# A change to a kernel

A Trainium2 kernel in Tile. Each change is traced through the code before it is run; then its result is given, and at the end why.

## The inputs

From the reference program:

~~~python
D_MODEL = 1024
BATCH = 1
SEQ = 512
DEPTH = 1
DEC_BATCH = 8
DEC_SEQ = 8
PAST_LEN = 4096
PAGE_SIZE = 128
N_META = 16
D_POOL = D_MODEL
POOL_WINDOWS = (2, 4, 8, 16)
N_POOL_GROUPS = len(POOL_WINDOWS)
POOL_GROUP_DIM = D_POOL // N_POOL_GROUPS
POOL_BUF = max(POOL_WINDOWS) - 1
D_INNER = 2 * D_MODEL
SSD_HEAD_DIM = 64
SSD_HEADS = D_INNER // SSD_HEAD_DIM
SSD_GROUPS = 4
HEADS_PER_GROUP = SSD_HEADS // SSD_GROUPS
D_STATE = 128
CONV_WIDTH = 4
CONV_DIM = D_INNER + 2 * SSD_GROUPS * D_STATE
CHUNK = 128
D_FF = 2816
FFN_CONV_WIDTH = 3
EPS = 1e-6
OFF_U = 0
OFF_Z = OFF_U + D_POOL
OFF_XBC = OFF_Z + D_INNER
OFF_DT = OFF_XBC + CONV_DIM
OFF_GA = OFF_DT + SSD_HEADS
OFF_GB = OFF_GA + D_MODEL
D_IN_TOTAL = OFF_GB + D_MODEL
kernel_name = 'hybrid_pool_ssd_convffn_step'
_first_inputs = setup_inputs
_narrow_inputs = setup_inputs
~~~

The reference program's inputs, by name, type and shape:

~~~text
x_prompt: float32 [1, 512, 1024]
x_sample: float32 [8, 8, 1024]
state_pool: float32 [1, 8, 15, 1024]
state_conv: float32 [1, 8, 3, 3072]
state_ssm: float32 [1, 8, 32, 64, 128]
state_ffn: float32 [1, 8, 2, 5632]
meta_tokens: float32 [16, 1024]
norm1_w: float32 [1, 1024]
w_in: float32 [1, 1024, 8224]
pool_w: float32 [1, 4, 256, 256]
pool_scale: float32 [1, 1024]
w_pool_out: float32 [1, 1024, 1024]
conv_w: float32 [1, 4, 3072]
conv_b: float32 [1, 3072]
dt_bias: float32 [1, 32]
a_log: float32 [1, 32]
d_skip: float32 [1, 32]
ssd_norm_w: float32 [1, 2048]
w_ssd_out: float32 [1, 2048, 1024]
w_o: float32 [1, 1024, 1024]
norm2_w: float32 [1, 1024]
w_up: float32 [1, 1024, 5632]
ffn_conv_w: float32 [1, 3, 5632]
ffn_conv_b: float32 [1, 5632]
w_down: float32 [1, 2816, 1024]
final_norm_w: float32 [1024]
~~~

## The kernel

This version passes the check below. Parts that the changes do not touch are left out, as marked.

~~~python
from contextlib import ExitStack
import concourse.bass as bass
import concourse.tile as tile
from concourse import mybir
from concourse.masks import make_identity
from concourse._compat import with_exitstack
F32 = mybir.dt.float32
F32R = mybir.dt.float32r
AF = mybir.ActivationFunctionType
ALU = mybir.AluOpType
NMETA, NP, NB, NJ = 16, 512, 8, 8
LP = NMETA + NP
NS = NB * NJ
T = LP + NS
A0 = 14
NA = T - A0
NY = T - NMETA
DM = 1024
KD = DM // 128
OFF_Z, OFF_X, OFF_B, OFF_C, OFF_DT, OFF_GA, OFF_GB = 1024, 3072, 5120, 5632, 6144, 6176, 7200
DFF = 2816
NF = DFF // 128
EPS = 1e-6
FULL = ((0, 296), (296, 592))
ALIVE = ((14, 304), (304, 592))
WBUFS = 2
PXB = 5
GHALF = ((0, 288), (288, 576))
CHUNKS = ((0, 128), (128, 128), (256, 128), (384, 128), (512, 80))
@with_exitstack
def hybrid_step(
    ctx: ExitStack,
    tc: tile.TileContext,
    x_prompt, x_sample, state_pool, state_conv, state_ssm, state_ffn, meta_tokens,
    norm1_w, w_in, pool_w, pool_scale, w_pool_out, conv_w, conv_b, dt_bias, a_log, d_skip,
    ssd_norm_w, w_ssd_out, w_o, norm2_w, w_up, ffn_conv_w, ffn_conv_b, w_down, final_norm_w,
    o_yp, o_ys, o_pp, o_pc, o_ph, o_pf, o_sp, o_sc, o_sh, o_sf,
):
    nc = tc.nc
    V, S, G, PE, DMA = nc.vector, nc.scalar, nc.gpsimd, nc.tensor, nc.sync
    cp = ctx.enter_context(tc.tile_pool(name="cp", bufs=1))
    wp = ctx.enter_context(tc.tile_pool(name="wp", bufs=1))
    ep = ctx.enter_context(tc.tile_pool(name="ep", bufs=1))
    sp = ctx.enter_context(tc.tile_pool(name="sp", bufs=1))
    pp = ctx.enter_context(tc.tile_pool(name="pp", bufs=1, space=bass.MemoryType.PSUM))
    dp = ctx.enter_context(tc.tile_pool(name="dp", bufs=1, space=bass.MemoryType.DRAM))
    count = [0]
    def nm(s):
        count[0] += 1
        return f"{s}{count[0]}"
    def slot(shape, dt=F32):
        return sp.tile(shape, dt, tag="T", bufs=9, name=nm("t"))
    def big(shape, dt=F32):
        return sp.tile(shape, dt, tag="S", bufs=20, name=nm("s"))
    def ext_tile(w=728):
        return ep.tile([128, w], F32, tag="ext", bufs=3, name=nm("ext"))
    def acc_tile(shape=(128, 620)):
        return ep.tile(list(shape), F32, tag="acc", bufs=3, name=nm("acc"))
    def tmp_tile(shape=(128, 512)):
        return ep.tile(list(shape), F32, tag="tmp", bufs=3, name=nm("tmp"))
    def mm_tile():
        return pp.tile([128, 512], F32, tag="mm", bufs=8 - PXB, name=nm("mm"))
    def px_tile():
        return pp.tile([128, 512], F32, tag="px", bufs=PXB, name=nm("px"))
    def f(ap):
        return ap.bitcast(F32)
    raws = {}
    def load_w(src, k0, kb, cols):
        key = (id(src), k0, kb, cols)
        if key not in raws:
            n = sum(w for _, w in cols)
            wr = wp.tile([128, 2048], F32, tag="wr", bufs=2, name=nm("wr"))[:, :kb * n].rearrange("p (k c) -> p k c", k=kb)
            o = 0
            for c, w in cols:
                DMA.dma_start(
                    out=wr[:, :, o:o + w],
                    in_=src[k0 * 128:(k0 + kb) * 128, c:c + w].rearrange("(k p) c -> p k c", p=128),
                )
                o += w
            if len(raws) == 2:
                del raws[next(iter(raws))]
            raws[key] = wr
        return raws[key]
    def split_w(wr, kb, n, spare=None):
        if spare:
            both = spare([128, 4, 128], F32R)
            wh, wl = both[:, 0:2, :], both[:, 2:4, :]
        else:
            wh = wp.tile([128, 8, 128], F32R, tag="wh", bufs=WBUFS, name=nm("wh"))
            wl = wp.tile([128, 8, 128], F32R, tag="wl", bufs=WBUFS, name=nm("wl"))
        S.activation(wh[:, :kb, :n], wr, AF.Copy)
        V.tensor_tensor(wl[:, :kb, :n], wr, f(wh[:, :kb, :n]), ALU.subtract)
        return wh, wl
    def mm3(o, w, k, m, act, a, b, first, last):
        (wh, wl), (hi, lo) = w, act
        PE.matmul(o, wl[:, k, :m], hi[:, a:b], start=first, stop=False)
        PE.matmul(o, wh[:, k, :m], hi[:, a:b], start=False, stop=False)
        PE.matmul(o, wh[:, k, :m], lo[:, a:b], start=False, stop=last)
    pend, due = [], []
    class Unit:
        def __init__(self, raw, at, kbs, acts, halves, post, n=128):
            self.raw, self.at, self.kbs, self.acts, self.halves, self.post, self.n = raw, at, kbs, acts, halves, post, n
            self.ws, self.k_outer, self.new, self.late, self.spare = None, False, mm_tile, False, big
            self.mate, self.mates = None, False
        def split(self):
            if self.ws is None:
                wr = self.raw() if callable(self.raw) else load_w(*self.raw)
                self.ws, k0 = [], 0
                for kb in self.kbs:
                    w = split_w(wr[:, k0:k0 + kb, self.at:self.at + self.n], kb, self.n, self.spare if kb == 2 else None)
                    self.ws += [(w, k) for k in range(kb)]
                    k0 += kb
                self.pss = []
        def product(self, halves=None, piece=None):
            acts, K = self.acts(), len(self.ws)
            if halves is None:
                halves = self.halves
            if not piece:
                self.pss += [self.new() for _ in halves]
            pss = self.pss[-len(halves):]
            cuts = [1] * K if self.k_outer else self.kbs
            k0 = 0
            if piece is not None:
                k0, cuts = sum(cuts[:piece]), cuts[piece:piece + 1]
            for kb in cuts:
                for (a, b), ps in zip(halves, pss):
                    for k in range(k0, k0 + kb):
                        w, i = self.ws[k]
                        mm3(ps[:self.n, :b - a], w, i, self.n, acts[k], a, b, k == 0, k == K - 1)
                k0 += kb
        def finish(self):
            for fn in due:
                fn()
            due.clear()
            now = pend[:]
            pend.clear()
            if self.late:
                due.append(lambda: self.post(self.pss))
            else:
                self.post(self.pss)
            due[:0] = [fn() for fn in now]
    def run(seq, nxt_units=()):
        units = [x for x in seq if isinstance(x, Unit)] + list(nxt_units)[:2]
        for u in units[:2]:
            u.split()
        i = 2
        for x in seq:
            if isinstance(x, Unit):
                if x.mate:
                    x.product(piece=0)
                    x.mate.product(piece=0)
                    x.product(piece=1)
                elif x.mates:
                    x.product(piece=1)
                else:
                    x.product()
                x.finish()
                if i < len(units):
                    units[i].split()
                i += 1
            else:
                x()
    def weave(units, steps):
        out, done = [], 0
        for i, u in enumerate(units):
            out.append(u)
            upto = (len(steps) * (i + 1)) // len(units)
            out += steps[done:upto]
            done = upto
        return out + steps[done:]
    def pairs(n, dt, new=big):
        return [new([128, 2, T], dt) for _ in range(n // 2)]
    def blk(tiles, k):
        return tiles[k // 2][:, k % 2, :]
    def inv_root(v4, tmp, out):
        S.activation(tmp, v4, AF.Sqrt)
        V.reciprocal(out, tmp)
        V.tensor_tensor(out, out, v4, ALU.mult)
        V.tensor_tensor(out, out, tmp, ALU.add)
        V.reciprocal(out, out)
    def load_x(c):
        xt = slot([128, DM])
        if c == 0:
            DMA.dma_start(out=xt[0:16, :], in_=meta_tokens[:, :])
            DMA.dma_start(out=xt[16:128, :], in_=x_prompt[0, 0:112, :])
        elif c < 4:
            DMA.dma_start(out=xt, in_=x_prompt[0, 128 * c - 16:128 * c + 112, :])
        else:
            DMA.dma_start(out=xt[0:16, :], in_=x_prompt[0, 496:512, :])
            DMA.dma_start(out=xt[16:80, :], in_=x_sample.rearrange("b j d -> (b j) d"))
        return xt
    n1r = slot([1, DM])
    DMA.dma_start(out=n1r, in_=norm1_w[0:1, :])
    xts = [load_x(0)]
    n1b = slot([128, DM])
    xts += [load_x(c) for c in range(1, 5)]
    ident = cp.tile([128, 128], F32, name="ident")
    make_identity(nc, ident)
    ones = cp.tile([128, 128], F32, name="ones")
    V.memset(ones, 1.0)
    eps4 = cp.tile([128, 2], F32, name="eps4")
    V.memset(eps4, EPS / 4)
    S.activation(eps4[:, 1:2], eps4[:, 0:1], AF.Sqrt)
    hnh, hnl = pairs(KD, F32R), pairs(KD, F32R)
    nv = cp.tile([128, 3, 8], F32, name="nv")
    POOLED, xin = (2, 4), list(xts)
    def tile_sq(c):
        q = CHUNKS[c][1]
        v, tmp = (nv[:q, i, c:c + 1] for i in range(2))
        S.activation(big([128, DM])[:q, :], xin[c][:q, :], AF.Square, accum_out=v)
        S.activation(tmp, v, AF.Sqrt, scale=0.25 / DM, bias=eps4[:q, 0:1])
    def tile_root(c):
        q = CHUNKS[c][1]
        v, tmp, r = (nv[:q, i, c:c + 1] for i in range(3))
        V.tensor_scalar(v, v, 0.25 / DM, EPS / 4, op0=ALU.mult, op1=ALU.add)
        V.reciprocal(r, tmp)
        V.scalar_tensor_tensor(r, r, v, tmp, op0=ALU.mult, op1=ALU.add)
        V.reciprocal(r, r)
    def tile_weight(c):
        q = CHUNKS[c][1]
        xw = big([128, DM])
        G.tensor_tensor(xw[:q, :], xts[c][:q, :], n1b[:q, :], ALU.mult)
        xts[c] = xw
    def tile_norm(c):
        q = CHUNKS[c][1]
        xt, r = xts[c][:q, :], nv[:q, 2, c:c + 1]
        if c in POOLED:
            S.activation(xt, xt, AF.Copy, scale=r)
        else:
            V.scalar_tensor_tensor(xt, xt, r, n1b[:q, :], op0=ALU.mult, op1=ALU.mult)
    turned = {}
    def tile_turn(c):
        q = CHUNKS[c][1]
        turned[c] = []
        for h in range(4):
            ps = px_tile().rearrange("p (k t) -> p k t", k=4)
            turned[c].append(ps)
            for k in range(2):
                PE.transpose(ps[:, k, :q], xts[c][:q, (2 * h + k) * 128:(2 * h + k + 1) * 128], ident[:q, :q])
    def tile_split(c):
        t0, q = CHUNKS[c]
        for h, ps in enumerate(turned[c]):
            hi, lo = hnh[h][:, :, t0:t0 + q], hnl[h][:, :, t0:t0 + q]
            S.activation(hi, ps[:, 0:2, :q], AF.Copy)
            V.tensor_tensor(lo, ps[:, 0:2, :q], f(hi), ALU.subtract)
    def spread_w():
        for u in range(2):
            ps = mm_tile()
            PE.matmul(ps, ones[0:1, :], n1r[:, 512 * u:512 * u + 512], start=True, stop=True)
            V.tensor_copy(n1b[:, 512 * u:512 * u + 512], ps)
    def warm_up(n):
        ps = mm_tile()
        for _ in range(n):
            PE.matmul(ps[:, 0:128], ones, ones, start=True, stop=True)
    hn = [(blk(hnh, k), blk(hnl, k)) for k in range(KD)]
    def in_units(cols, halves, post, n=128):
        out = []
        for i, c in enumerate(cols):
            if i % 2 == 0:
                two = cols[i:i + 2]
                if len(two) == 2 and two[1] == two[0] + 128:
                    load = ((two[0], 256),)
                else:
                    load = tuple((x, n) for x in two)
            out.append(Unit((w_in_m, 0, KD, load), 128 * (i % 2), [KD], lambda: hn, halves,
                            lambda pss, i=i: post(i, pss), n))
        return out
    def mat_units(src, k0, kbs, wide, acts, halves, post):
        out = []
        for m in range(KD):
            out.append(Unit((src, k0, sum(kbs), ((128 * wide * (m // wide), 128 * wide),)), 128 * (m % wide), kbs,
                            acts, halves, lambda pss, m=m: post(m, pss)))
        return out
    w_in_m, w_po_m, w_so_m, w_o_m, w_up_m, w_dn_m = (w[0] for w in (w_in, w_pool_out, w_ssd_out, w_o, w_up, w_down))
    plT = slot([128, 8, 124])
    prm = cp.tile([128, 8, 4], F32, name="prm")
    scT = cp.tile([128, 24, 29], F32, tag="feat", name="scT")
    rows = []
    def load_params():
        DMA.dma_start(out=o_sp[0, :, 0:7, :], in_=state_pool[0, :, 8:15, :])
        r = big([124, DM])
        DMA.dma_start(out=r[0:120, :], in_=state_pool[0].rearrange("b r c -> (b r) c"))
        DMA.dma_start(out=r[120:121, :], in_=pool_scale[0:1, :])
        DMA.dma_start(out=r[121:122, :], in_=norm2_w[0:1, :])
        DMA.dma_start(out=r[122:124, :], in_=ssd_norm_w[0].rearrange("(r c) -> r c", r=2))
        rows.append(r)
        for q in range(3):
            r = big([29, DM])
            cs = slice(q * DM, (q + 1) * DM)
            DMA.dma_start(out=r[0:24, :], in_=state_conv[0].rearrange("b r c -> (b r) c")[:, cs])
            DMA.dma_start(out=r[24:28, :], in_=conv_w[0, :, cs])
            DMA.dma_start(out=r[28:29, :], in_=conv_b[0:1, cs])
            rows.append(r)
    def params():
        for h in range(2):
            ps = px_tile()[:, :4 * 124].rearrange("p (k r) -> p k r", k=4)
            for k in range(4):
                PE.transpose(ps[:, k, :], rows[0][:, (4 * h + k) * 128:(4 * h + k + 1) * 128], ident[:124, :124])
            S.activation(plT[:, 4 * h:4 * h + 4, :], ps, AF.Copy)
        G.tensor_copy(prm, plT[:, :, 120:124])
        for q in range(3):
            ps = px_tile()[:, :8 * 29].rearrange("p (k r) -> p k r", k=8)
            for k in range(8):
                PE.transpose(ps[:, k, :], rows[1 + q][:, k * 128:(k + 1) * 128], ident[:29, :29])
            S.activation(scT[:, 8 * q:8 * q + 8, :], ps, AF.Copy)
        G.tensor_scalar(scT[:, :, 24:29], scT[:, :, 24:29], 0.5, None, op0=ALU.mult)
    def pscale(k):
        return prm[:, k, 0:1]
    def n2w(k):
        return prm[:, k, 1:2]
    def ssdw(k):
        return prm[:, k % 8, 2 + k // 8:3 + k // 8]
    WD = 224
    TAIL = slice(128, WD)
    hv = cp.tile([32, 2], F32, name="hv")
    for i, src in enumerate((dt_bias, d_skip)):
        DMA.dma_start(out=hv[:, i:i + 1], in_=src[0].rearrange("(h o) -> h o", o=1))
    al = cp.tile([128, 1], F32, name="al")
    for c in range(4):
        DMA.dma_start(out=al[32 * c:32 * c + 32, :], in_=a_log[0].rearrange("(h o) -> h o", o=1))
    cumD = dp.tile([4, 32, 128], F32, name="cumD")
    cumDt = dp.tile([32, 96], F32, name="cumDt")
    ecumD = dp.tile([4, 32, 128], F32, name="ecumD")
    ecumDt = dp.tile([32, 96], F32, name="ecumDt")
    TK = cp.tile([128, 3, 160], F32, name="TK")
    ecp = cp.tile([128, 2, 32], F32, name="ecp")
    spr = cp.tile([128, 304], F32, name="spr")
    el = spr[:, 0:160]
    elS = spr[:, 160:288].rearrange("p (b k) -> p b k", b=8)
    Dq = spr[:, 288:304]
    dd = {}
    def dt_post(i, pss):
        wa, wb = slot([128, 4, WD + 1]), slot([128, 4, WD + 1])
        xb, e, s, s2 = (wa[:, i, :WD] for i in range(4))
        G.memset(xb, 0.0)
        G.tensor_scalar(wa[:, 1, WD:WD + 1], al, -1.0, None, op0=ALU.mult)
        p0, p1 = pss
        for c in range(5):
            o = xb[32 * c:32 * c + 32, 0:128] if c < 4 else xb[0:32, TAIL]
            ps = p0[:32, 128 * c:128 * c + 128] if c < 2 else p1[:32, 128 * c - 256:128 * c - 128] if c < 4 else p1[:32, 240:336]
            V.tensor_scalar(o, ps, hv[:, 0:1], None, op0=ALU.add)
        S.activation(e, xb, AF.Abs)
        ea = wa[:, 1, :]
        S.activation(ea, ea, AF.Exp, scale=-1.0)
        dd.update(wa=wa, wb=wb)
    def dt_chain():
        wa, wb = dd["wa"], dd["wb"]
        xb, e, s, s2 = (wa[:, i, :WD] for i in range(4))
        V.tensor_scalar(s, e, 2.0, None, op0=ALU.add)
        V.reciprocal(s, s)
        V.tensor_tensor(s, s, e, ALU.mult)
        V.tensor_tensor(s2, s, s, ALU.mult)
        p = e
        V.tensor_scalar(p, s2, 1.0 / 15, None, op0=ALU.mult)
        for d in (13, 11, 9, 7, 5, 3):
            V.scalar_tensor_tensor(p, p, 1.0 / d, s2, op0=ALU.add, op1=ALU.mult)
        V.scalar_tensor_tensor(p, p, 1.0, s, op0=ALU.add, op1=ALU.mult)
        V.tensor_scalar(xb, xb, 0.0, None, op0=ALU.max)
        dt, da, cum, ecum = (wb[:, i, :WD] for i in range(4))
        V.scalar_tensor_tensor(dt, p, 2.0, xb, op0=ALU.mult, op1=ALU.add)
# ... lines 361 to 378 left out
        V.tensor_tensor(dtw, dtw, dt, ALU.mult)
        for d, dtl, src in ((cumD, cumDt, cum), (ecumD, ecumDt, ecum)):
            S.dma_start(out=d.rearrange("c h t -> (c h) t"), in_=src[:, 0:128])
            S.dma_start(out=dtl[:, :], in_=src[0:32, TAIL])
        dd.update(dt=dt, cum=cum, ecum=ecum, dtw=dtw)
    def dt_spread():
        dt, cum, ecum, dtw = dd["dt"], dd["cum"], dd["ecum"], dd["dtw"]
        i32 = ident[:32, :32]
        pa, pb = px_tile(), px_tile()
        for i, src in enumerate((cum, dt, dtw)):
            PE.transpose(pa[:, 128 * i:128 * i + 128], src[:, 0:128], ident)
            PE.transpose(pb[:96, 32 * i:32 * i + 32], src[0:32, TAIL], i32)
        S.activation(TK[:, :, 0:128], pa[:, 0:384].rearrange("p (i r) -> p i r", i=3), AF.Copy)
        S.activation(TK[:96, :, 128:160], pb[:96, 0:96].rearrange("p (i r) -> p i r", i=3), AF.Copy)
# ... lines 393 to 397 left out
        G.tensor_copy(ecpad[:, :, :, 0:8], ecum[0:32, 160:WD].rearrange("h (u b j) -> h u b j", u=2, b=4))
        pc = px_tile()
        for u in range(2):
            PE.transpose(pc[:, 32 * u:32 * u + 32], scr[:32, 128 * u:128 * u + 128], i32)
        S.activation(ecp, pc[:, 0:64].rearrange("p (u h) -> p u h", u=2), AF.Copy)
        V.tensor_reduce(par, i32.rearrange("p (k e) -> p e k", e=2), axis=mybir.AxisListType.X, op=ALU.add)
        V.tensor_reduce(half, i32.rearrange("p (k e) -> p k e", e=2), axis=mybir.AxisListType.X, op=ALU.add)
        V.tensor_copy(scr[:32, 256:384].rearrange("p (e k) -> p e k", e=2), par.unsqueeze(2).to_broadcast([32, 2, 64]))
        G.tensor_scalar(dg, ident, ecum[:, 127:128], None, op0=ALU.mult)
# ... lines 407 to 410 left out
        )
        G.tensor_scalar(hrow[:, 160:176], half, hv[:, 1:2], None, op0=ALU.mult)
        pd = px_tile()
        PE.matmul(pd[:, 0:128], ones, dg, start=True, stop=True)
        PE.matmul(pd[:, 128:160], ones[:32, :], hrow[:, 0:32], start=True, stop=True)
        PE.matmul(pd[:, 160:304], scr[:32, 256:384], hrow[:, 32:176], start=True, stop=True)
        S.activation(spr, pd[:, :304], AF.Copy)
    cm = cp.tile([128, 128], F32, name="cm")
    G.memset(cm, 1.0)
    G.affine_select(out=cm, in_=cm, pattern=[[1, 128]], compare_op=ALU.is_ge, fill=0.0, base=0, channel_multiplier=-1)
    tm = cp.tile([96, 96], F32, name="tm")
    G.memset(tm, 1.0)
    G.affine_select(out=tm, in_=tm, pattern=[[1, 96]], compare_op=ALU.is_ge, fill=0.0, base=0, channel_multiplier=-1)
    G.affine_select(out=tm[:, 32:96], in_=tm[:, 32:96], pattern=[[-8, 8], [0, 8]], compare_op=ALU.is_ge, fill=0.0,
                    base=-32, channel_multiplier=1)
    bm = cp.tile([96, 4], F32, name="bm")
    b0 = bm[0:32, :]
    G.memset(b0, 1.0)
    G.affine_select(out=b0, in_=b0, pattern=[[-8, 4]], compare_op=ALU.is_ge, fill=0.0, base=0, channel_multiplier=1)
    G.affine_select(out=b0, in_=b0, pattern=[[8, 4]], compare_op=ALU.is_ge, fill=0.0, base=7, channel_multiplier=-1)
# ... lines 431 to 434 left out
    SEG = 15 + NJ
    W = 15 + LP + NB * SEG
    def u_post(k, pss, halves=FULL):
        p0, p1 = pss
        ext = ext_tile(W + 1)
        smp = ext[:, 15 + LP:W].rearrange("p (b r) -> p b r", b=NB)
        G.memset(ext[:, 0:15], 0.0)
        G.tensor_copy(smp[:, :, 0:15], plT[:, k, 0:120].rearrange("p (b r) -> p b r", b=NB))
        m = halves[0][1]
        S.activation(ext[:, 15:15 + m], p0[:, :m], AF.Copy)
        S.activation(ext[:, 15 + m:543], p1[:, :LP - m], AF.Copy)
        S.activation(smp[:, :, 15:23], p1[:, LP - m:T - m].rearrange("p (b j) -> p b j", b=NB), AF.Copy)
        G.tensor_copy(un[:, k, 0:15], ext[:, 528:543])
        G.tensor_copy(un[:, k, 15:79].rearrange("p (b j) -> p b j", b=NB), smp[:, :, 15:23])
        if k % 2 == 0:
            dh.extend(pairs(2, F32R))
            dl.extend(pairs(2, F32R))
        g = k // 2
        win = 2 << g
        cur, step = ext, 1
        while step < win:
            nxt = ext_tile(W + 1)
            lo = 2 * step - 1
            V.tensor_tensor(nxt[:, lo:W], cur[:, lo:W], cur[:, lo - step:W - step], ALU.add)
            cur, step = nxt, 2 * step
        d = acc_tile()
        V.scalar_tensor_tensor(d[:, A0:LP], cur[:, 15 + A0:15 + LP], 1.0 / win, ext[:, 15 + A0:15 + LP],
                               op0=ALU.mult, op1=ALU.subtract)
        V.scalar_tensor_tensor(
            d[:, LP:T].rearrange("p (b j) -> p b j", b=NB),
            cur[:, 15 + LP:W].rearrange("p (b r) -> p b r", b=NB)[:, :, 15:23], 1.0 / win, smp[:, :, 15:23],
            op0=ALU.mult, op1=ALU.subtract)
        if win == 16:
            V.scalar_tensor_tensor(d[:, 14:15], cur[:, 29:30], 1.0 / 15, ext[:, 29:30], op0=ALU.mult, op1=ALU.subtract)
        S.activation(blk(dh, k)[:, A0:T], d[:, A0:T], AF.Copy)
        V.tensor_tensor(blk(dl, k)[:, A0:T], d[:, A0:T], f(blk(dh, k)[:, A0:T]), ALU.subtract)
    def u_state():
        urow = slot([79, DM])
        for h in range(2):
            ps = px_tile()
            for k in range(4):
                PE.transpose(ps[:79, 128 * k:128 * k + 128], un[:, 4 * h + k, :], ident)
            S.activation(urow[:, 512 * h:512 * h + 512], ps[:79, :], AF.Copy)
        DMA.dma_start(out=o_pp[0, 0], in_=urow[0:15, :])
        for b in range(NB):
            DMA.dma_start(out=o_sp[0, b, 7:15, :], in_=urow[15 + 8 * b:23 + 8 * b, :])
    def pool_post(m, pss):
        if m % 2 == 0:
            plh.extend(pairs(2, F32R))
            pll.extend(pairs(2, F32R))
        for (a, b), ps in zip(ALIVE, pss):
            hi, lo = blk(plh, m)[:, a:b], blk(pll, m)[:, a:b]
            S.activation(hi, ps[:, :b - a], AF.Copy, scale=pscale(m))
            V.scalar_tensor_tensor(lo, ps[:, :b - a], pscale(m), f(hi), op0=ALU.mult, op1=ALU.subtract)
    pool_m = []
    def pool_load():
        for i in range(2):
            t = slot([128, 2, 2, 256])
            for e in range(2):
                DMA.dma_start(out=t[:, e], in_=pool_w[0, 2 * i + e].rearrange("(k p) c -> p k c", p=128))
            pool_m.append(t)
    pool_units = [
        Unit(lambda m=m: pool_m[m // 4][:, m // 2 % 2], 128 * (m % 2), [2],
             lambda g=m // 2: [(blk(dh, 2 * g + i), blk(dl, 2 * g + i)) for i in range(2)], ALIVE,
             lambda pss, m=m: pool_post(m, pss))
        for m in range(KD)
    ]
    for u in pool_units:
        u.spare = slot
    mAD = dp.tile([KD, 128, NA], F32, name="mAD")
    gAD = dp.tile([KD, 128, NA], F32, name="gAD")
    tbD = dp.tile([KD, 128, NA], F32, name="tbD")
    def ga_post(m, pss):
        t = acc_tile()
        for (a, b), ps in zip(ALIVE, pss):
            S.activation(t[:, a - A0:b - A0], ps[:, :b - a], AF.Tanh, scale=0.5)
        DMA.dma_start(out=gAD[m], in_=t[:, :NA])
    def a_post(m, pss):
        t = ext_tile()
        DMA.dma_start(out=t[:, :NA], in_=gAD[m])
        for (a, b), ps in zip(ALIVE, pss):
            v = t[:, a - A0:b - A0]
            V.scalar_tensor_tensor(v, v, 1.0, ps[:, :b - a], op0=ALU.add, op1=ALU.mult)
        DMA.dma_start(out=mAD[m], in_=t[:, :NA])
    def gb_post(m, pss):
        t = acc_tile()
        for (a, b), ps in zip(ALIVE, pss):
            S.activation(t[:, a - A0:b - A0], ps[:, :b - a], AF.Tanh, scale=0.5)
        DMA.dma_start(out=tbD[m], in_=t[:, :NA])
    ncv = []
    xs, bcs = [], []
    def rows_at(dst, R, K, n, kb):
        k0 = kb - kb % n
        m = min(n, K - k0)
        return dst[:, R * k0 + kb - k0:R * (k0 + m):m].rearrange("p (i r) -> p i r", i=9)
    def conv_unit(kb, pss, dst):
# ... lines 531 to 538 left out
        if not ncv:
            ncv.append(big([128, 27 * 24]))
        G.tensor_copy(rows_at(ncv[0], 27, 24, 4, kb),
                      ext[:, 528:627].rearrange("p (i r) -> p i r", i=9)[:, :, 0:3])
# ... lines 543 to 554 left out
    def conv_post(g, i, pss):
        if i == 0:
            bcs.append(big([128, 2, T]))
        if i == 2:
            xs.extend(pairs(4, F32))
        kb = (16 + g, 20 + g, 4 * g, 4 * g + 1, 4 * g + 2, 4 * g + 3)[i]
        conv_unit(kb, pss, bcs[g][:, i, :] if i < 2 else blk(xs, 4 * g + i - 2))
    def conv_units(g):
        cols = [OFF_B + 128 * g, OFF_C + 128 * g] + [OFF_X + 128 * (4 * g + i) for i in range(4)]
        return in_units(cols, FULL, lambda i, pss: conv_post(g, i, pss))
    def rows_out(src, R, K, n, outs):
        for i, k0 in enumerate(range(0, K, n)):
            m = min(n, K - k0)
            if i % 4 == 0:
                ps, rw = px_tile(), slot([R * n, 4, 128])
            cs = slice(128 * (i % 4), 128 * (i % 4) + 128)
            PE.transpose(ps[:R * m, cs], src[:, R * k0:R * (k0 + m)], ident)
            S.activation(rw[:R * m, i % 4], ps[:R * m, cs], AF.Copy)
            for r0, r, out in outs:
                DMA.dma_start(out=out[:, 128 * k0:128 * (k0 + m)].rearrange("r (k c) -> r k c", c=128),
                              in_=rw[r0 * m:(r0 + r) * m, i % 4])
    def conv_states():
        rows_out(ncv[0], 27, 24, 4, ((0, 3, o_pc[0, 0]), (3, 24, o_sc[0].rearrange("b r c -> (b r) c"))))
    def rows_of(state, b, hs):
        return state[0, b, hs].rearrange("h p n -> (h p) n").rearrange("(j q) n -> q j n", q=128)
    def ssd_steps(g):
        hs = slice(8 * g, 8 * g + 8)
        st = {}
        def bt(i):
            return bcs[g][:, i, :]
        def x_(j):
            return blk(xs, 4 * g + j)
        def x2_(i):
            return xs[2 * g + i]
        def begin():
            st["hT"] = cp.tile([128, 512], F32, tag="hT", bufs=2, name=nm("hT"))
        def local(c):
            t0, q = (LP - 32, 96) if c == 4 else CHUNKS[c]
            ts_ = slice(t0, t0 + q)
            B, C = bt(0), bt(1)
            seg = slot([128, 8, 128])
            sg = seg[:q, :, :q]
            src = cumDt[hs, :] if c == 4 else cumD[c, hs, :]
            DMA.dma_start(out=sg, in_=src.unsqueeze(0).to_broadcast([q, 8, q]))
            sums_ = TK[:q, 0, 32 * c + 8 * g:32 * c + 8 * g + 8]
            V.tensor_tensor(sg, sg, sums_.unsqueeze(2).to_broadcast([q, 8, q]), ALU.max)
            for h in range(8):
                S.activation(seg[:q, h, :q], seg[:q, h, :q], AF.Exp, scale=-1.0, bias=sums_[:, h:h + 1])
            psc = px_tile()
            PE.matmul(psc[:q, 0:q], B[:, ts_], C[:, ts_], start=True, stop=True)
            PE.transpose(psc[:q, 128:256], B[:, ts_], ident)
# ... lines 606 to 609 left out
            xb = ep.tile([96, 640], F32, tag="xb", bufs=1, name=nm("xb")) if c == 4 else xp[:, 512:1152]
            S.activation(xb[:q, 512:640], psc[:q, 128:256], AF.Copy)
            psx = px_tile()
            for j in range(4):
                PE.transpose(psx[:q, 128 * j:128 * j + 128], x_(j)[:, ts_], ident)
            for i, o in enumerate((xp[:q, 0:512], xb[:q, 0:512])):
                V.tensor_tensor(o.rearrange("p (h d) -> p h d", h=8), psx[:q, :].rearrange("p (h d) -> p h d", h=8),
                                TK[:q, i + 1, 32 * c + 8 * g:32 * c + 8 * g + 8].unsqueeze(2).to_broadcast([q, 8, 64]),
                                ALU.mult)
            st[c] = seg, xp, xb
        def inside(c):
            t0, q = (LP - 32, 96) if c == 4 else CHUNKS[c]
            seg, xp, _ = st[c]
            skip = LP - 16 - t0 if c == 4 else 0
            psy = px_tile().rearrange("p (j t) -> p j t", j=4)
            for j in range(4):
                for e_ in range(2):
# ... lines 627 to 632 left out
        def decays(c):
            nt = 16 if c == 4 else 128
            ecb = slot([128, 4, 128])
            src = (ecumDt[hs, 16:32] if c == 4 else ecumD[c, hs, :]).rearrange("(j e) t -> e j t", e=2)
            for e_ in range(2):
                DMA.dma_start(out=ecb[64 * e_:64 * e_ + 64, :, :nt], in_=src[e_:e_ + 1].to_broadcast([64, 4, nt]))
            return ecb
        def carry(c):
            t0, nt = (LP - 16, 16) if c == 4 else (CHUNKS[c][0], 128)
            hT = st["hT"]
            if c:
                psi = px_tile().rearrange("p (j t) -> p j t", j=4)
                for j in range(4):
                    PE.matmul(psi[:, j, :nt], hT[:, 128 * j:128 * j + 128], bt(1)[:, t0:t0 + nt], start=True, stop=True)
            psS = px_tile()
            xb = st.pop(c)[2]
            if c == 4:
                Bq = ep.tile([96, 128], F32, tag="b3", bufs=1, name=nm("b3"))
# ... lines 651 to 666 left out
        def sample_turn(u):
# ... lines 668 to 675 left out
            for b in range(4):
                psT = px_tile()
                for j in range(4):
                    PE.transpose(psT[:, 128 * j:128 * j + 128], h0s[b // 2][:, b % 2, j, :], ident)
                st["turned"] = S.activation(st["hS"][b // 2][:, b % 2, :], psT, AF.Copy)
        def sample_in(u):
            if u == 0:
                Cp = ep.tile([128, NB, 32], F32, tag="Cp", bufs=1, name=nm("Cp"))
# ... lines 684 to 686 left out
            hS = st.pop("hS")
            psI = px_tile()
            for b in range(4):
                mm = PE.matmul(psI[32 * b:32 * b + 32, :], st["Cp"][:, 4 * u + b, :], hS[b // 2][:, b % 2, :], start=True, stop=True)
                tc.add_manual_dep(mm.ins, st["turned"].ins.name,
                                  mybir.DependencyInfo(mybir.DependencyClass.NoSync, mybir.DependencyReason.DATA),
                                  reason="the four stay together")
            t = tmp_tile()
            V.tensor_tensor(t.rearrange("p (h d) -> p h d", h=8), psI.rearrange("p (h d) -> p h d", h=8),
                            ecp[:, u, hs].unsqueeze(2).to_broadcast([128, 8, 64]), ALU.mult)
            psU = px_tile()
            for j in range(4):
                PE.transpose(psU[:, 128 * j:128 * j + 128], t[:, 128 * j:128 * j + 128], ident)
# ... lines 700 to 702 left out
        def sample_x(u):
            xb = st[4][2][32 + 32 * u:64 + 32 * u, :]
            XB = slot([96, 2, 512], F32R)
# ... lines 706 to 708 left out
            b3 = ep.tile([96, 128], F32R, tag="b3", bufs=1, name=nm("b3"))
# ... lines 710 to 716 left out
        def sample_out(u):
            h0s, XB = st["h0"], st["XB"]
            for j in range(4):
                psN = px_tile()
                PE.matmul(psN, XB[:, 0, 128 * j:128 * j + 128], XB[:, 1, :], start=True, stop=True)
                for i in range(2):
                    v = h0s[i][:, :, j, :]
                    for b in range(2):
                        S.activation(v[:, b], v[:, b], AF.Copy, scale=elS[:, 4 * u + 2 * i + b, 4 * g + j:4 * g + j + 1])
                    V.tensor_tensor(v, v, psN[:, 256 * i:256 * i + 256].rearrange("p (b n) -> p b n", b=2), ALU.add)
            for b in range(4):
                DMA.dma_start(out=rows_of(o_sh, 4 * u + b, hs), in_=h0s[b // 2][:, b % 2])
        def end():
            psH = px_tile()
            for j in range(4):
                PE.transpose(psH[:, 128 * j:128 * j + 128], st["hT"][:, 128 * j:128 * j + 128], ident)
            hO = tmp_tile()
            S.activation(hO, psH, AF.Copy)
            DMA.dma_start(out=rows_of(o_ph, 0, hs), in_=hO.rearrange("q (j n) -> q j n", j=4))
        def go(fn, *a):
            return lambda: fn(*a)
        def ahead(c):
            st["e", c] = decays(c)
# ... lines 740 to 751 left out
    def rnorm(sq, n, use):
        ps = px_tile()
        for c, a in enumerate(NC5):
            PE.matmul(ps[:116, c:c + 1], sq[:, a:a + 116], ones[:, 0:1], start=True, stop=True)
        w = ep.tile([116, 3, 8], F32, tag="rn", bufs=1, name=nm("rn"))
# ... lines 757 to 759 left out
        def spread():
            pa, pb = px_tile(), px_tile()
            for c in range(5):
                o = pb[:, 0:116] if c == 4 else pa[:, 116 * c:116 * c + 116]
                PE.transpose(o, r[:, c:c + 1].to_broadcast([116, 128]), ident[:116, :116])
            use(pa[:, 0:464], 0, 464)
            use(pb[:, 2:116], 464, NA)
        return spread
    sums = {}
    def square_sum(key, src):
        if key not in sums:
            sums[key] = ep.tile([128, NA], F32, tag="sqs", bufs=1, name=nm("sqs"))
            S.activation(sums[key], src, AF.Square)
        else:
            t = acc_tile()
            S.activation(t[:, :NA], src, AF.Square)
            G.tensor_tensor(sums[key], sums[key], t[:, :NA], ALU.add)
    yn = []
    def z_post(k, pss):
        v = blk(xs, k)
        t = acc_tile()
        for (a, b), ps in zip(ALIVE, pss):
            w = t[:, a - A0:b - A0]
            S.activation(w, ps[:, :b - a], AF.Tanh, scale=0.5)
            V.scalar_tensor_tensor(w, w, 1.0, ps[:, :b - a], op0=ALU.add, op1=ALU.mult)
        V.scalar_tensor_tensor(v[:, A0:T], t[:, :NA], 0.5, v[:, A0:T], op0=ALU.mult, op1=ALU.mult)
        square_sum(k // 4, v[:, A0:T])
        if k % 4 == 3:
            pend.append(lambda: y_norm(k // 4))
    def y_norm(g):
        def use(r, a, b):
            for i in range(4 * g, 4 * g + 4):
                w = blk(xs, i)[:, A0 + a:A0 + b]
                V.scalar_tensor_tensor(w, w, ssdw(i), r, op0=ALU.mult, op1=ALU.mult)
        return rnorm(sums[g], 512, use)
    def y_split(g):
        yh, yl = pairs(4, F32R), pairs(4, F32R, slot)
        for i in range(4):
            w = blk(xs, 4 * g + i)[:, A0:T]
            hi, lo = blk(yh, i)[:, A0:T], blk(yl, i)[:, A0:T]
            S.activation(hi, w, AF.Copy)
            V.tensor_tensor(lo, w, f(hi), ALU.subtract)
            yn.append((blk(yh, i), blk(yl, i)))
    EARLY = ((0, 256), (256, 592))
    WARM = 6
    dt_unit = in_units([OFF_DT], EARLY, dt_post, 32)[0]
    u_units = in_units([128 * i for i in range(8)], FULL, u_post)
    for u in u_units[0:2]:
        u.raw = w_in_m, 0, KD, ((u.raw[3][0][0] + u.at, 128),)
        u.at = 0
    u_units[0].post = lambda pss: u_post(0, pss, EARLY)
    G_ = [conv_units(g) for g in range(4)]
    a_units = mat_units(w_po_m, 0, [8], 2, lambda: [(blk(plh, k), blk(pll, k)) for k in range(KD)], ALIVE, a_post)
    ga = in_units([OFF_GA + 128 * i for i in range(8)], ALIVE, ga_post)
    gb = in_units([OFF_GB + 128 * i for i in range(8)], ALIVE, gb_post)
    z = in_units([OFF_Z + 128 * i for i in range(16)], ALIVE, z_post)
    first = [dt_unit, u_units[0]]
    with tc.manual_schedule():
        warm_up(3)
        spread_w()
        warm_up(WARM)
        tile_sq(0)
        tile_root(0)
        tile_norm(0)
        tile_sq(1)
        tile_turn(0)
        tile_weight(2)
        tile_root(1)
        tile_norm(1)
        tile_sq(2)
        tile_split(0)
        tile_turn(1)
        tile_root(2)
        tile_sq(3)
        first[0].split()
        tile_split(1)
        tile_norm(2)
        tile_weight(4)
        tile_root(3)
        first[0].new = first[1].new = mm_tile
        first[0].product(EARLY[0:1])
        tile_turn(2)
        first[1].split()
        load_params()
        tile_norm(3)
        tile_sq(4)
        tile_split(2)
        tile_turn(3)
        first[1].product(EARLY[0:1])
        tile_root(4)
        tile_split(3)
        tile_norm(4)
        tile_turn(4)
        tile_split(4)
        first[0].new = first[1].new = px_tile
        first[0].product(EARLY[1:2])
        u_units[1].split()
        first[1].product(EARLY[1:2])
    dt_unit.finish()
    params()
    u_units[0].finish()
    def mix(a, b):
        out = sorted([((i + 0.5) / len(a), 0, x) for i, x in enumerate(a)] + [((i + 0.5) / len(b), 1, x) for i, x in enumerate(b)],
                     key=lambda t: t[:2])
        return [x for _, _, x in out]
    seq = u_units[1:2] + [dt_chain] + u_units[2:5] + [dt_spread] + u_units[5:6] + [pool_load] + u_units[6:] + G_[0][:2] + [u_state] + mix(ga, pool_units) + G_[0][2:]
    seq += weave(a_units + G_[1], ssd_steps(0))
    seq += weave(mix(G_[2], z[0:4]), ssd_steps(1))
    seq += weave(mix(G_[3], z[4:8]), ssd_steps(2))
    seq += weave([*gb[:2], *z[8:12], *gb[2:5]], ssd_steps(3))
    seq += [lambda: conv_states(), z[12], z[13], lambda: y_split(0), z[14], lambda: y_split(1), z[15], lambda: y_split(2),
            gb[5], gb[6], gb[7], lambda: y_split(3)]
    mh, ml = [], []
    def merge_post(m, pss):
        if m % 2 == 0:
            mh.extend(pairs(2, F32R))
            ml.extend(pairs(2, F32R))
        mA, tb = ext_tile(), acc_tile()
        DMA.dma_start(out=mA[:, :NA], in_=mAD[m])
        DMA.dma_start(out=tb[:, :NA], in_=tbD[m])
        for (a, b), ps in zip(ALIVE, pss):
            v = tb[:, a - A0:b - A0]
            hi, lo = blk(mh, m)[:, a:b], blk(ml, m)[:, a:b]
            V.scalar_tensor_tensor(v, v, 1.0, ps[:, :b - a], op0=ALU.add, op1=ALU.mult)
            V.tensor_tensor(v, v, mA[:, a - A0:b - A0], ALU.add)
            S.activation(hi, v, AF.Copy)
            V.tensor_tensor(lo, v, f(hi), ALU.subtract)
    ffT = cp.tile([128, 44, 20], F32, tag="feat", name="ffT")
    def ff_params():
        for q in range(6):
            n = min(8, 44 - 8 * q)
            rows = big([20, DM])
            cs = slice(q * DM, q * DM + 128 * n)
            DMA.dma_start(out=rows[0:16, :128 * n], in_=state_ffn[0].rearrange("b r c -> (b r) c")[:, cs])
            DMA.dma_start(out=rows[16:19, :128 * n], in_=ffn_conv_w[0, :, cs])
            DMA.dma_start(out=rows[19:20, :128 * n], in_=ffn_conv_b[0:1, cs])
            ps = px_tile()[:, :160].rearrange("p (k r) -> p k r", k=8)
            for k in range(n):
                PE.transpose(ps[:, k, :], rows[:, 128 * k:128 * k + 128], ident[:20, :20])
            S.activation(ffT[:, 8 * q:8 * q + n, :], ps[:, :n, :], AF.Copy)
        G.tensor_scalar(ffT[:, 0:NF, 16:20], ffT[:, 0:NF, 16:20], 0.5, None, op0=ALU.mult)
    merge = mat_units(w_so_m, 0, [8, 8], 1, lambda: yn, ALIVE, merge_post)
    run(seq, merge)
    x2 = pairs(KD, F32, slot)
    x2h, x2l, xr = [], [], []
    xTs = []
    def x_turn(m):
        xT = acc_tile()
        pa, pb = px_tile(), px_tile()
        for c, (t0, q) in enumerate(CHUNKS):
            o = pb[:, :q] if c == 4 else pa[:, t0:t0 + q]
            PE.transpose(o, xr[c][:q, 128 * m:128 * m + 128], ident[:q, :q])
        S.activation(xT[:, 0:512], pa, AF.Copy)
        S.activation(xT[:, 512:592], pb[:, :80], AF.Copy)
        xTs.append(xT)
    def o_post(m, pss):
# ... lines 916 to 926 left out
        if m + 1 < KD:
            x_turn(m + 1)
    o_units = mat_units(w_o_m, 0, [8], 2, lambda: [(blk(mh, k), blk(ml, k)) for k in range(KD)], ALIVE, o_post)
    o_units[0].k_outer = True
    run(merge[:2] + [ff_params] + merge[2:] + [lambda: xr.extend(load_x(c) for c in range(5))], o_units)
    x2s = []
    def x2_norm():
        return rnorm(sums["n2"], DM, lambda r, a, b: S.activation(rs2[:, a:b], r, AF.Copy))
    nff, rs2 = slot([128, 18 * 44]), slot([128, NA])
    LF = LP - A0
    WF = LF + 8 * NB
# ... lines 938 to 955 left out
    def parts(ap):
        return ap[:, 0:NP], ap[:, 514:594].rearrange("p (b r) -> p b r", b=NB)[:, :, 0:8]
    gates = {}
    gh, gl = [], []
    def gate_post(j, pss):
        ext, acc, w = ffn_conv(j, pss)
        S.activation(ext[:, 0:w], acc[:, 0:w], AF.Tanh)
        V.scalar_tensor_tensor(ext[:, 0:w], ext[:, 0:w], 1.0, acc[:, 0:w], op0=ALU.add, op1=ALU.mult)
        gates[j] = ext
# ... lines 965 to 977 left out
    def ff_units(j0, nj):
        out = []
        for j in range(j0, j0 + nj):
            for o, post in ((0, gate_post), (NF, val_post)):
                c = 128 * (o + j - j % 2)
                out.append(Unit((w_up_m, 0, KD, ((c, 256),)), 128 * (j % 2), [KD], lambda: x2s, ALIVE,
                                lambda pss, j=j, post=post: post(j, pss)))
        return out
    def ff_states():
        rows_out(nff, 18, 44, 7, ((0, 2, o_pf[0, 0]), (2, 16, o_sf[0].rearrange("b r c -> (b r) c"))))
    fwb, yts = [], {}
    ssq = cp.tile([128, 5, 8], F32, name="ssq")
    G.memset(ssq, 1.0)
    LAST = ((0, 320), (320, 576))
    TILES = (((0, 128), (128, 128), (256, 64)), ((320, 128), (448, 128)))
    def down_post(m, halves, pss):
        v = blk(x2, m)
        for (a, b), ps in zip(halves, pss):
            o = v[:, NMETA + a:NMETA + b]
            V.tensor_tensor(o, o, ps[:, :b - a], ALU.add)
    def out_begin():
        fwb.append(big([128, DM]))
        DMA.dma_start(out=fwb[0], in_=final_norm_w.unsqueeze(0).to_broadcast([128, DM]))
    def out_block(h, m):
        v = blk(x2, m)
        ms = slice(128 * m, 128 * m + 128)
        if m == 0:
            yts[h] = [big([128, DM]) for _ in TILES[h]]
        for i, (t, n) in enumerate(TILES[h]):
            ps = px_tile()[:n, :128]
            PE.transpose(ps, v[:, NMETA + t:NMETA + t + n], ident)
            junk = tmp_tile()
            S.activation(junk[:n, :128], ps, AF.Square, accum_out=ssq[:n, 3 * h + i, m:m + 1])
            V.tensor_tensor(yts[h][i][:n, ms], ps, fwb[0][:n, ms], ALU.mult)
    rf = cp.tile([128, 3, 8], F32, name="rf")
    def out_half(h):
        cs = slice(3 * h, 3 * h + len(TILES[h]))
        v, tmp, r = (rf[:, i, cs] for i in range(3))
        V.tensor_reduce(v, ssq[:, cs, :], axis=mybir.AxisListType.X, op=ALU.add)
        V.tensor_scalar(v, v, 0.25 / DM, EPS / 4, op0=ALU.mult, op1=ALU.add)
        inv_root(v, tmp, r)
        for i, (t, n) in enumerate(TILES[h]):
            r = rf[:n, 2, 3 * h + i:3 * h + i + 1]
            for u in range(2):
# ... lines 1022 to 1032 left out
    def down_units(j0, kbs, halves):
        return mat_units(w_dn_m, j0, kbs, 1, lambda: [(blk(gh, j0 + k), blk(gl, j0 + k)) for k in range(sum(kbs))], halves,
                         lambda m, pss: down_post(m, halves, pss))
    up = ff_units(0, 12)
    x_turn(0)
    run(o_units, up)
    x2s += [(blk(x2h, k), blk(x2l, k)) for k in range(KD)]
    pend.append(x2_norm)
    up[0].late, up[1].new, up[0].k_outer = True, px_tile, True
    down0 = down_units(0, [6, 6], GHALF)
    last = down_units(12, [8, 2], LAST)
    last[0].mate, last[1].mates, last[1].new = last[1], True, px_tile
    seq = up + down0 + ff_units(12, 10) + [out_begin, last[0]]
    for m in range(1, 6):
        seq += [last[m], *([ff_states] if m == 2 else []), lambda m=m: out_block(0, m - 1), lambda m=m: out_block(1, m - 1)]
    run(seq, last[6:])
    S.activation(eps4[:, 1:2], ssq[:, 0, 0:1], AF.Sqrt)
    last[7].split()
    for h in range(2):
        for m in (6, 7):
            u = last[m]
            u.product(LAST[h:h + 1])
            down_post(m, LAST[h:h + 1], u.pss[h:])
            if m == 7:
                out_block(h, 6)
                out_block(h, 7)
                out_half(h)
            elif h == 0:
                out_block(0, 5)
                out_block(1, 5)
_INS = ['x_prompt', 'x_sample', 'state_pool', 'state_conv', 'state_ssm', 'state_ffn', 'meta_tokens', 'norm1_w', 'w_in',
        'pool_w', 'pool_scale', 'w_pool_out', 'conv_w', 'conv_b', 'dt_bias', 'a_log', 'd_skip', 'ssd_norm_w', 'w_ssd_out',
        'w_o', 'norm2_w', 'w_up', 'ffn_conv_w', 'ffn_conv_b', 'w_down', 'final_norm_w']
_OUTS = [(1, 512, 1024), (8, 8, 1024), (1, 1, 15, 1024), (1, 1, 3, 3072), (1, 1, 32, 64, 128), (1, 1, 2, 5632),
         (1, 8, 15, 1024), (1, 8, 3, 3072), (1, 8, 32, 64, 128), (1, 8, 2, 5632)]
def kernel(**inputs):
# ... lines 1069 to 1073 left out
    for name in _INS:
        a = _np.ascontiguousarray(inputs[name])
        arrays[f"in_{name}_dram"] = a
        args.append(nc.dram_tensor(f"in_{name}_dram", a.shape, mybir.dt.from_np(a.dtype), kind="ExternalInput").ap())
    for i, shape in enumerate(_OUTS):
        args.append(nc.dram_tensor(f"out_{i}_dram", shape, F32, kind="ExternalOutput").ap())
# ... lines 1080 to 1084 left out
~~~

## The check

Each version is built for the chip and then run in the instruction-level simulator with its race detector on. The run must end, and the outputs must be finite and agree with the reference within bounds. A version can fail by a data race, a semaphore race, a deadlock, NaN or inf, wrong values, a read of memory that it has not written, or a refusal by the build. The simulator fills memory that was never written with NaN and refuses most reads of bytes that still belong to an earlier tile. Tile gives a tile its slot at its first write; tiles of one tag take their slots in the order in which the code first writes them, while other ready work may be reordered; a deadlock over slots is found when the kernel is built. The race detector takes semaphore waits and drains, with what follows from them, as order. Queue order serves between TensorE's matmuls and transposes, except in the row-tile case below; on another engine it does not order a compute instruction's write after an earlier compute instruction's read, whatever the distance. It also counts as data races, when nothing orders them, two engines on one PSUM bank and 32-partition quadrant, reads included; two matmuls from different row tiles of one tiling mode into one bank and quadrant; and two Pool instructions in which different Q7 cores both read or both write the same 16 partitions, the cores being counted from each operand's start partition. A wait on an engine's compute instruction covers its earlier compute instructions. Most reads of SBUF or PSUM bytes last written under another tensor's name are refused, padding included.

## Change 1, to the kernel above

~~~diff
--- before.py
+++ after.py
@@ -82,7 +82,10 @@
             raws[key] = wr
         return raws[key]
     def split_w(wr, kb, n, spare=None):
-        if spare:
+        if n == 32:
+            both = big([128, 16, 32], F32R)
+            wh, wl = both[:, 0:8, :], both[:, 8:16, :]
+        elif spare:
             both = spare([128, 4, 128], F32R)
             wh, wl = both[:, 0:2, :], both[:, 2:4, :]
         else:
@@ -219,7 +222,10 @@
     def tile_weight(c):
         q = CHUNKS[c][1]
         xw = big([128, DM])
-        G.tensor_tensor(xw[:q, :], xts[c][:q, :], n1b[:q, :], ALU.mult)
+        mul = G.tensor_tensor(xw[:q, :], xts[c][:q, :], n1b[:q, :], ALU.mult)
+        tc.add_manual_dep(mul.ins, done[1].ins.name,
+                          mybir.DependencyInfo(mybir.DependencyClass.Sync, mybir.DependencyReason.DATA),
+                          reason="it would hold up VectorE")
         xts[c] = xw
     def tile_norm(c):
         q = CHUNKS[c][1]
@@ -227,8 +233,8 @@
         if c in POOLED:
             S.activation(xt, xt, AF.Copy, scale=r)
         else:
-            V.scalar_tensor_tensor(xt, xt, r, n1b[:q, :], op0=ALU.mult, op1=ALU.mult)
-    turned = {}
+            done[c] = V.scalar_tensor_tensor(xt, xt, r, n1b[:q, :], op0=ALU.mult, op1=ALU.mult)
+    turned, done = {}, {}
     def tile_turn(c):
         q = CHUNKS[c][1]
         turned[c] = []
@@ -313,11 +319,12 @@
     WD = 224
     TAIL = slice(128, WD)
     hv = cp.tile([32, 2], F32, name="hv")
-    for i, src in enumerate((dt_bias, d_skip)):
-        DMA.dma_start(out=hv[:, i:i + 1], in_=src[0].rearrange("(h o) -> h o", o=1))
     al = cp.tile([128, 1], F32, name="al")
-    for c in range(4):
-        DMA.dma_start(out=al[32 * c:32 * c + 32, :], in_=a_log[0].rearrange("(h o) -> h o", o=1))
+    def load_heads():
+        for i, src in enumerate((dt_bias, d_skip)):
+            DMA.dma_start(out=hv[:, i:i + 1], in_=src[0].rearrange("(h o) -> h o", o=1))
+        for c in range(4):
+            DMA.dma_start(out=al[32 * c:32 * c + 32, :], in_=a_log[0].rearrange("(h o) -> h o", o=1))
     cumD = dp.tile([4, 32, 128], F32, name="cumD")
     cumDt = dp.tile([32, 96], F32, name="cumDt")
     ecumD = dp.tile([4, 32, 128], F32, name="ecumD")
@@ -813,7 +820,8 @@
     ga = in_units([OFF_GA + 128 * i for i in range(8)], ALIVE, ga_post)
     gb = in_units([OFF_GB + 128 * i for i in range(8)], ALIVE, gb_post)
     z = in_units([OFF_Z + 128 * i for i in range(16)], ALIVE, z_post)
-    first = [dt_unit, u_units[0]]
+    u_units[1].post = lambda pss: u_post(1, pss, EARLY)
+    first = [dt_unit, u_units[0], u_units[1]]
     with tc.manual_schedule():
         warm_up(3)
         spread_w()
@@ -823,46 +831,55 @@
         tile_norm(0)
         tile_sq(1)
         tile_turn(0)
-        tile_weight(2)
+        warm_up(3)
         tile_root(1)
         tile_norm(1)
+        tile_weight(2)
+        tile_split(0)
         tile_sq(2)
-        tile_split(0)
         tile_turn(1)
-        tile_root(2)
-        tile_sq(3)
+        warm_up(3)
         first[0].split()
         tile_split(1)
+        tile_root(2)
         tile_norm(2)
         tile_weight(4)
+        for u in first:
+            u.new = mm_tile
+        first[0].product(EARLY[0:1])
+        first[1].split()
+        tile_sq(3)
+        load_heads()
+        tile_turn(2)
+        first[1].product(EARLY[0:1])
         tile_root(3)
-        first[0].new = first[1].new = mm_tile
-        first[0].product(EARLY[0:1])
-        tile_turn(2)
-        first[1].split()
+        tile_split(2)
+        tile_norm(3)
         load_params()
-        tile_norm(3)
+        first[2].split()
+        tile_turn(3)
         tile_sq(4)
-        tile_split(2)
-        tile_turn(3)
-        first[1].product(EARLY[0:1])
         tile_root(4)
+        first[2].product(EARLY[0:1])
+        tile_norm(4)
         tile_split(3)
-        tile_norm(4)
         tile_turn(4)
         tile_split(4)
-        first[0].new = first[1].new = px_tile
+        for u in first:
+            u.new = px_tile
         first[0].product(EARLY[1:2])
-        u_units[1].split()
         first[1].product(EARLY[1:2])
+        u_units[2].split()
+        first[2].product(EARLY[1:2])
     dt_unit.finish()
     params()
     u_units[0].finish()
+    u_units[1].finish()
     def mix(a, b):
         out = sorted([((i + 0.5) / len(a), 0, x) for i, x in enumerate(a)] + [((i + 0.5) / len(b), 1, x) for i, x in enumerate(b)],
                      key=lambda t: t[:2])
         return [x for _, _, x in out]
-    seq = u_units[1:2] + [dt_chain] + u_units[2:5] + [dt_spread] + u_units[5:6] + [pool_load] + u_units[6:] + G_[0][:2] + [u_state] + mix(ga, pool_units) + G_[0][2:]
+    seq = u_units[2:3] + [dt_chain] + u_units[3:5] + [dt_spread] + u_units[5:6] + [pool_load] + u_units[6:] + G_[0][:2] + [u_state] + mix(ga, pool_units) + G_[0][2:]
     seq += weave(a_units + G_[1], ssd_steps(0))
     seq += weave(mix(G_[2], z[0:4]), ssd_steps(1))
     seq += weave(mix(G_[3], z[4:8]), ssd_steps(2))
~~~

### Trace

1. Hunks in order.
- `split_w`: for `n == 32` (only `dt_unit`) `wh`/`wl` come from one `big([128, 16, 32], F32R)` tile, tag "S", not from tags "wh"/"wl".
- `tile_weight`: adds a Sync edge from the GpSimd multiply to `done[1]`.
- `tile_norm`: records the VectorE instruction in `done[c]`.
- `hv`/`al` DMAs move into `load_heads()`.
- `u_units[1]` joins `first`, its post uses `EARLY`.
- The manual block is reordered: two more `warm_up(3)` (tag "mm"), a third early product, `u_units[2].split()` in the block (tags "wr", "wh", "wl", "mm", "px").
- `u_units[1].finish()` added; `seq` starts at `u_units[2]`.

2. Shapes in `split_w`. `both[:, 0:8, :]` is [128, 8, 32]; `kb = 8`, `n = 32`, so `wh[:, :8, :32]` fits. `mm3` reads `wh[:, k, :32]` and `wl[:, k, :32]`, k = 0..7, written by `S.activation` and `V.tensor_tensor` in the same call. 2048 bytes per partition is below the 4736 bytes of `[128, 2, T]`, so tag "S" does not grow. It holds one more slot: 8 hn, 5 square scratch tiles, 2 `xw`, 4 parameter rows and this one make 20 = `bufs`, and the scratch tiles free at once.

3. `done[1]`. `tile_norm(1)` (1 is not in `POOLED`) is traced before `tile_weight(2)` and `tile_weight(4)`, so the key exists. The edge points from a later instruction to an earlier one and closes no cycle. `tile_sq(2)` follows `tile_weight(2)`, as before, but it reads `xin[c]`, the copy of the original list, so it squares the unweighted tile.

4. Per-chunk order, which must be sq, root, norm, turn, split. Chunk 2: weight, sq, root, norm, turn, split. Chunk 3: sq, root, norm, turn, split. Chunk 4: weight, sq, root, norm, turn, split. All hold. First-half products read hn columns 0:256, written by `tile_split(0)` and `tile_split(1)`, both earlier. `hv` and `al` are first read in `dt_post`, after `load_heads()`.

5. Tag "mm", `bufs = 8 - PXB = 3`. Sequence: warm, spread ×2, warm(6), warm, warm, then dt half 0, u0 half 0, u1 half 0. Warm-up tiles have no reader and free after their matmuls. The last three are held until the `finish()` calls, after the block: 3 of 3. Nothing else asks for "mm" until `u_units[2].product()` in `run`, after those posts. No cycle here.

6. Tag "px", 5 slots. Each `tile_turn` takes 4 tiles, freed by `tile_split`. Order: turn0, split0, turn1, split1, turn2, split2, turn3, split3, turn4, split4. Each split is traced before the next turn, and the splits need only the transposes. After split4 the three second-half products hold 3. `dt_post` frees one; `params()` cycles its five tiles through the rest, each freed by its own ScalarE copy. Sufficient.

7. Tags "wh"/"wl", `WBUFS = 2`. Does the third split in the block find a slot?
- `first[0].split()`: none (step 2).
- `first[1].split()` (u0): slot A, read until `first[1].product(EARLY[1:2])`.
- `first[2].split()` (u1): slot B, read until `first[2].product(EARLY[1:2])`.
- `u_units[2].split()`: needs A. It is traced after `first[1].product(EARLY[1:2])`, whose matmuls need only hn and a px slot. A frees without any instruction behind the waiting ScalarE copy.
- `run(seq, merge)`: `units[:2]` are u2 (split already, `self.ws` set) and u3. u3 needs B, freed by `first[2].product(EARLY[1:2])`, which needs split4 and a px slot, both ahead.
Two slots suffice because dt left the tag.

8. Tag "wr", `bufs=2`, and the `raws` cache. dt loads raw 1, u0 raw 2 (columns 0:128), u1 raw 3 (evicts dt's key; dt's raw was read out by its split). u2 loads `((256, 256),)` as raw 4, evicting u0's. u3 has the same key and hits the cache, `at = 128`. The DMA for raw 3 waits on dt's split, traced earlier; raw 4 waits on u0's split. `load_heads` and `load_params` sit on the same queue between them; their "S" slots are free by step 2. No cycle.

9. `u_post(1, pss, EARLY)`. `self.pss` is [mm tile, px tile], halves (0, 256) and (256, 592), width 336 ≤ 512. With `m = 256`: `ext[:, 15:271]` from `p0[:, :256]`; `ext[:, 271:543]` from `p1[:, :272]`; samples from `p1[:, 272:336]`, 64 columns. All were written by the products. `product` picks `self.pss[-1:]` for each single half, and `k == 0` sets `start` on a fresh bank. The lambda replaces the `FULL` post before use. `finish` order is k = 0, 1, then 2, so `dh.extend` at even k precedes `blk(dh, 1)`.

10. Order of `dt_chain`. It reads `dd["wa"]`, set in `dt_post`, which ran in `dt_unit.finish()`. Tag "T", 9 slots: `n1r`, `n1b`, five `xts`, `plT`, `un`, `wa`, `wb`; `n1r` and the x tiles are freed by then, and no "T" request was moved. The parts of `dt_chain` and `dt_spread` left out are not changed. Every u unit from 2 to 7 appears once in the new `seq`.

11. PSUM banks and engines. The added warm-ups write a "mm" tile with TensorE only, all 128 rows. Each live tile has its own bank; reuse of a slot from `spread_w` follows the release after `V.tensor_copy`. The dt product writes 32 partitions from start partition 0 with K = 128, one row tile. In `split_w`, `wh` and `wl` are disjoint halves of one SBUF tile: ScalarE writes columns of `wh`, VectorE reads them and writes `wl`, ordered by Tile's tracked dependency. The slot's earlier tenant is released first, and only written bytes are read, 16 × 32 elements in all.

12. Weighing. No fault follows from the printed lines. The tight places are "mm" at 3 of 3 and "wh"/"wl" at 2 of 2. The riskiest new access is `u_units[2].split()` writing slot A; it is closed by `first[1].product(EARLY[1:2])` standing on the line before it, and by the `n == 32` branch keeping dt out of the tag. The forecast is a pass, with a slot deadlock as the remaining risk.

Verdict before the run: it passes the check (chance of passing: 85 in 100).

### Result

The version passed the check. It also gave the right result on a Trainium2 chip.

## Why change 1 passed

A near version deadlocked:

~~~text
DeadlockException: Deadlock detected!
Tile Cp520_4103 (needed by I-4104, InstMemset from kernel.py::688) is waiting for a slot of tag 'Cp' of pool 'ep' (bufs=1); all of that tag's slots are held by Cp355_2825.
Tile wh55_346 (needed by I-348, InstActivation from kernel.py::91) is waiting for a slot of tag 'wh' of pool 'wp' (bufs=2); all of that tag's slots are held by wh37_217, wh42_263.
Tile wr98_666 (needed by I-667, InstDMACopy from kernel.py::75) is waiting for a slot of tag 'wr' of pool 'wp' (bufs=2); all of that tag's slots are held by wr54_344, wr69_473.
If the tiles on a line above must be live at the same time, raise bufs= for their tag or give some of them another tag.
[cut]
~~~

From that version to this one:

~~~diff
--- before.py
+++ after.py
@@ -83,5 +83,8 @@
         return raws[key]
     def split_w(wr, kb, n, spare=None):
-        if spare:
+        if n == 32:
+            both = big([128, 16, 32], F32R)
+            wh, wl = both[:, 0:8, :], both[:, 8:16, :]
+        elif spare:
             both = spare([128, 4, 128], F32R)
             wh, wl = both[:, 0:2, :], both[:, 2:4, :]
~~~

The tightest place is the tag pair "wh"/"wl", `WBUFS = 2`. The split weights of a unit in `first` stay live until its `product(EARLY[1:2])`, which reads hn columns 256:592 and so follows `tile_split(4)`. The change splits three units (`dt_unit`, `u_units[0]`, `u_units[1]`) before that point. The deciding rule comes from the code and the message: tiles of one tag that must be live together may not exceed `bufs`. The branch `if n == 32: both = big([128, 16, 32], F32R)` moves dt to tag "S", leaving two on two slots.

Without it, wh55_346 (needed by I-348, the `S.activation` of `first[2].split()`, line 91 of that version) finds both slots held by wh37_217 and wh42_263, dt and u0. The `nm` counter fixes these names: the printed block makes 5 `nm` calls from dt's "wh" tile to u0's and 13 from u0's to u1's, the gaps from 37 to 42 and from 42 to 55. Their last readers are traced after `first[2].product(EARLY[0:1])`, which needs the waiting tile, and after `tile_split(3)` and `tile_split(4)`, whose ScalarE copies stand behind the waiting one in the manual block. The "wr" line likely follows: wr54_344, named just before wh55_346, is u1's raw tile, never read out. The "Cp" line is likely downstream too. Tile found this while building, so no program existed.

The original kernel also kept dt in "wh"; there `u_units[1].split()` was traced after `first[0].product(EARLY[1:2])`, so only two were live. The chip run confirms this version's values.

The trace in hindsight. The forecast was right. Step 7 decided it: u0 and u1 fill both "wh" slots, dt is out of the tag, and `u_units[2].split()` follows u0's last product. The near version confirms "because dt left the tag".

Step 8 is false in one sentence: `load_heads` and `load_params` "sit on the same queue between them; their "S" slots". Both are traced before `first[2].split()`, between raw 2 and raw 3, and `load_heads` takes no "S" tile, since `hv` and `al` are `cp` tiles. The no-cycle finding stands.

Step 10 rested partly on left-out lines of `dt_chain` and `dt_spread`. The result settles step 12's slot-deadlock doubt, "mm" at 3 of 3 included.

To carry over. When a change starts another unit early in a hand-ordered block, count for each tag the tiles that must be live together, and compare with `bufs`. If a new write must wait for a slot, check that the freeing read does not stand behind it or depend on it.
